# A change to a kernel

A Trainium2 kernel in raw Bass. Each change is traced through the code before it is run; then its result is given, and at the end why.

## The inputs

From the reference program:

~~~python
D_MODEL = 1024
BATCH = 1
SEQ = 256
DEPTH = 1
D_MIX = D_MODEL
SSM_WIDTH = D_MIX // 2
POOL_WIDTH = D_MIX // 4
CONV_WIDTH = D_MIX - SSM_WIDTH - POOL_WIDTH
SSM_GROUP = 16
SSM_GROUPS = SSM_WIDTH // SSM_GROUP
SSM_STATE = 64
STEP_MIN = 1e-3
STEP_MAX = 1e-1
LAMBDA_RE_MAX = -1e-4
POOL_WINDOWS = (2, 4, 8, 16)
POOL_GROUP = POOL_WIDTH // len(POOL_WINDOWS)
CONV_K = 3
IN_WIDTH = SSM_WIDTH + POOL_WIDTH + 3 * CONV_WIDTH
N_EXPERTS = 32
TOP_K = 4
D_EXPERT = D_MODEL
SWIGLU_LIMIT = 7.0
SWIGLU_ALPHA = 1.702
EXPERT_BLOCK = 256
NORM_EPS = 1e-5
kernel_name = 'hymba_s5_pool_shortconv_moe'
_drawn_inputs = setup_inputs
def setup_inputs(seed: int = 0) -> dict:
    key = jax.random.key(seed)
    ks = jax.random.split(key, 28)
    f32 = jnp.float32
    def nrm(k, shape, scale):
        return scale * jax.random.normal(k, shape, f32)
    G, P, H = SSM_GROUPS, SSM_STATE, SSM_GROUP
    return {
        'x': nrm(ks[0], (BATCH, SEQ, D_MODEL), 1.0),
        'norm_mix': 1.0 + nrm(ks[1], (DEPTH, D_MODEL), 0.02),
        'w_in': nrm(ks[2], (DEPTH, D_MODEL, IN_WIDTH), D_MODEL ** -0.5),
        'ssm_lam_re': -0.5 + nrm(ks[3], (DEPTH, G, P), 0.01),
        'ssm_lam_im': math.pi * jnp.arange(P, dtype=f32) + nrm(ks[4], (DEPTH, G, P), 0.01),
        'ssm_b_re': nrm(ks[5], (DEPTH, G, P, H), (2 * H) ** -0.5),
        'ssm_b_im': nrm(ks[6], (DEPTH, G, P, H), (2 * H) ** -0.5),
        'ssm_c_re': nrm(ks[7], (DEPTH, G, H, P), (2 * P) ** -0.5),
        'ssm_c_im': nrm(ks[8], (DEPTH, G, H, P), (2 * P) ** -0.5),
        'ssm_d': nrm(ks[9], (DEPTH, SSM_WIDTH), 1.0),
        'ssm_log_step': jax.random.uniform(ks[10], (DEPTH, G), f32, math.log(STEP_MIN), math.log(STEP_MAX)),
        'ssm_w_glu': nrm(ks[11], (DEPTH, SSM_WIDTH, SSM_WIDTH), SSM_WIDTH ** -0.5),
        'ssm_b_glu': nrm(ks[12], (DEPTH, SSM_WIDTH), 0.02),
        'pool_w': nrm(ks[13], (DEPTH, len(POOL_WINDOWS), POOL_GROUP, POOL_GROUP), POOL_GROUP ** -0.5),
        'pool_scale': 1.0 + nrm(ks[14], (DEPTH, POOL_WIDTH), 0.1),
        'conv_w': nrm(ks[15], (DEPTH, CONV_K, CONV_WIDTH), CONV_K ** -0.5),
        'branch_norm': 1.0 + nrm(ks[16], (DEPTH, D_MIX), 0.02),
        'w_out': nrm(ks[17], (DEPTH, D_MIX, D_MODEL), D_MIX ** -0.5),
        'norm_ffn': 1.0 + nrm(ks[18], (DEPTH, D_MODEL), 0.02),
        'router_w': nrm(ks[19], (DEPTH, D_MODEL, N_EXPERTS), D_MODEL ** -0.5),
        'router_b': nrm(ks[20], (DEPTH, N_EXPERTS), 0.01),
        'w_gate_up': nrm(ks[21], (DEPTH, N_EXPERTS, D_MODEL, 2 * D_EXPERT), D_MODEL ** -0.5),
        'b_gate_up': nrm(ks[22], (DEPTH, N_EXPERTS, 2 * D_EXPERT), 0.02),
        'w_down': nrm(ks[23], (DEPTH, N_EXPERTS, D_EXPERT, D_MODEL), D_EXPERT ** -0.5),
        'b_down': nrm(ks[24], (DEPTH, N_EXPERTS, D_MODEL), 0.02),
        'final_norm': 1.0 + nrm(ks[25], (D_MODEL,), 0.02),
    }
def setup_inputs(seed=0):
    import zlib
    import numpy as np
    out = dict(_drawn_inputs(seed))
    spreads = {}
    factors = {'ssm_lam_re': 8.0,
     'ssm_b_glu': 5.025,
     'router_b': 3.367,
     'b_gate_up': 6.834,
     'b_down': 7.831,
     'final_norm': 2.804}
    for name, (base, spread) in spreads.items():
        noise = np.random.default_rng([zlib.crc32(name.encode()), seed]).standard_normal(out[name].shape)
        drawn = base * np.exp(spread * noise) if base else spread * noise
        out[name] = __import__('jax').numpy.asarray(drawn.astype(out[name].dtype))
    for name, factor in factors.items():
        out[name] = (out[name] * factor).astype(out[name].dtype)
    return out
~~~

## The kernel

This version passes the check below. Parts that the changes do not touch are left out, as marked.

~~~python
import math
from contextlib import ExitStack
import numpy as np
import concourse.bass as bass
from concourse import mybir
F32 = mybir.dt.float32
I32 = mybir.dt.int32
ALU = mybir.AluOpType
ACT = mybir.ActivationFunctionType
AX_X = mybir.AxisListType.X
P = 128
TOK = 256
D = 1024
NT = TOK // P
NK = D // P
G, ST, H = 32, 64, 16
# ... lines 17 to 19 left out
NE = 32
TOPK = 4
FE = 1024
SLOTS = 64
ROUNDS = TOK // SLOTS
PAIRS = NE // 2
PADT = 16
WINDOWS = (2, 4, 8, 16)
# ... lines 28 to 34 stand in the diff
C_ID, C_ONE, C_SU, C_D32, C_D16, C_IOTA, C_RC, C_END = 0, 128, 256, 384, 416, 432, 496, 1008
V_NM, V_BN, V_BG, V_PS, V_CW, V_NF, V_DS, V_RB, V_PW, V_RW, V_END = 0, 8, 16, 20, 22, 28, 36, 40, 72, 328, 584
S_LR, S_LI, S_LS, S_BR, S_BI, S_CR, S_CI, S_KR, S_KI, S_END = 0, 16, 32, 48, 304, 560, 816, 1072, 1584, 2096
# ... lines 38 to 42 left out
class Signals:
    def __init__(self, sem):
        self.ld_ssm = sem("ld_ssm")
# ... lines 46 to 51 left out
        self.ld_bias = sem("ld_bias")
# ... lines 53 to 55 left out
        self.unit_used = sem("unit_used")
# ... lines 57 to 67 left out
        self.hc_ready = sem("hc_ready")
        self.proj_full = sem("proj_full")
        self.proj_out = sem("proj_out")
# ... lines 71 to 76 left out
        self.k_full = sem("k_full")
# ... lines 78 to 93 left out
        self.w_out_ready = sem("w_out_ready")
        self.poolmm = sem("poolmm")
        self.raw_pool = sem("raw_pool")
# ... lines 97 to 101 left out
        self.yt_full = sem("yt_full")
# ... lines 103 to 105 left out
        self.z_done = sem("z_done")
# ... lines 107 to 115 left out
        self.xo_full = sem("xo_full")
        self.xo_out = sem("xo_out")
# ... lines 118 to 138 left out
        self.sel_ready = sem("sel_ready")
        self.hot_ready = sem("hot_ready")
        self.scat_ready = sem("scat_ready")
        self.pg_full = sem("pg_full")
        self.pg_free = sem("pg_free")
        self.t_full = sem("t_full")
        self.t_free = sem("t_free")
        self.gu_free = sem("gu_free")
        self.y_free = sem("y_free")
        self.g_ready = sem("g_ready")
# ... lines 149 to 156 stand in the diff
        self.dve_step = sem("dve_step")
# ... lines 158 to 163 stand in the diff
    with ctx:
        def sb(name, n, dt=F32):
# ... lines 166 to 172 stand in the diff
        acc = sb("acc", NT * D)
        xn = sb("xn", NT * D)
        bias = sb("bias", 2 * FE)
        bdn = sb("bdn", D)
        fn = sb("fn", D)
        arena = sb("arena", 15360)
        small = sb("small", 900)
        flag = sb("flag", 1, I32)
        expi = sb("expi", NP, I32)
        ps = ctx.enter_context(nc.psum_tensor("ps", [P, 8, 512], F32))
        def at(buf, off, n):
            return buf[:, off:off + n]
        def r3(ap, a):
            return ap.rearrange("p (a b) -> p a b", a=a)
        def r4(ap, a, b):
            return ap.rearrange("p (a b c) -> p a b c", a=a, b=b)
        ident = at(cst, C_ID, 128)
# ... lines 190 to 193 left out
        iota = at(cst, C_IOTA, SLOTS)
        rcnt = r3(at(cst, C_RC, 512), 2)
        xg = r3(at(arena, 0, 2048), NK)
        raw_pc = r3(at(arena, 0, 1024), 4)
# ... lines 198 to 203 left out
        th2 = r3(at(arena, 7168, 1024), 4)
        raw_s = r3(at(arena, 8192, 1024), 4)
        sq_s = r3(at(arena, 9216, 1024), 4)
        gbt = at(arena, 10240, 4096).rearrange("p (g e r s) -> p g e r s", g=NP, e=2, r=2)
        vbuf = at(arena, 10240, 34 * 32)
        g1, g2, g3, zz = (at(arena, 10240 + 1024 * i, 1024) for i in range(4))
        spf = at(arena, 14336, NC * 32)
        sp = spf.rearrange("p (c r g) -> p c r g", c=NC, r=2)
        xht4 = at(arena, 0, 2048).rearrange("p (k i t) -> p i k t", k=NK, i=NT).rearrange(
# ... lines 213 to 221 stand in the diff
        c_pos = [at(prm, S_CR + 256 * i, 256) for i in range(2)]
        c_neg = [at(acc, 1536 + 256 * i, 256) for i in range(2)]
        vt_sb = at(acc, 0, 1024).rearrange("p (g r e s) -> p g r e s", g=4, r=2, e=2)
        sz = at(acc, 0, 2048).rearrange("p (r g e c) -> p r g e c", r=2, g=NP, e=2)
        xt = r3(xn[:, :], NK)
        pool_p, pool_a, pool_b = (r3(at(xn, 544 * i, 544), 2) for i in range(3))
        pooled, cgs, bgs = (r3(at(bias, 512 * i, 512), 2) for i in range(3))
        u_sb = at(bdn, 0, 1024).rearrange("p (g q c) -> p g q c", g=8, q=4)
        z_sb = at(fn, 0, 1024).rearrange("p (g j h) -> p g j h", g=8, j=L8)
# ... lines 231 to 242 left out
        pw = r4(pow_f, 2, 9)
# ... lines 244 to 246 left out
        epsc = sm(2)
        r1, ss1, sd1 = sm(2), sm(4), sm(2)
        r_cp, r_s = sm(4), sm(2)
        ff_ss, ff_sd, ff_r = sm(2), sm(2), sm(2)
        dsk = r3(sm(64), 4)
# ... lines 252 to 269 stand in the diff
            return ps[:, b, :].rearrange("p (g e r s) -> p g e r s", g=2, e=2, r=2)[:, :, :, r, :]
        def v_src(r):
            return ps[:, 6 + r, :].rearrange("p (g c) -> p g c", c=NC)
        def linker(eng, stepped):
            n = [0]
            def link(ins):
                n[0] += 1
                ins.then_inc(stepped, 1)
# ... lines 278 to 284 stand in the diff
            return ap.rearrange("p (k j c) -> p k j c", k=k, j=L8)
        w_in_k, w_out_k, w_glu_k = (w.rearrange("(k p) f -> p k f", p=P) for w in (w_in, w_out, w_glu))
        front = [(w_in_k[:, 4 * i:4 * i + 4, 0:512], 4) for i in range(2)]
# ... lines 288 to 291 left out
        assert len(front) == FRONT_UNITS
        block = ctx.enter_context(nc.Block())
        @block.sync
        def _(sync):
            for i in range(2):
                sync.dma_start(at(xn, 1024 * i, 1024), x_t[:, 1024 * i:1024 * i + 1024]).then_inc(s.ld_xt[i], 16)
            for n, (src, k) in enumerate(front):
                if n == 2:
                    sync.dma_start(cst[:, :], consts).then_inc(s.ld_cst, 16)
                    sync.dma_start(prm[:, S_CR:S_END], ssm[:, S_CR:S_END]).then_inc(s.ld_cs, 16)
# ... lines 302 to 330 stand in the diff
            tt = nc.gpsimd.tensor_tensor
            pool.wait_ge(s.sq_x, 2)
            link(tt(sqx[:, 0:4], sqx[:, 0:4], sqx[:, 4:8], ALU.add))
# ... lines 334 to 343 left out
            for g0 in (0, n8):
                t3 = tmp_p.rearrange("p (g j h) -> p g j h", g=n8, j=L8)
                for part, (a, b) in enumerate(((c_pos[0], c_neg[1]), (c_neg[0], c_neg[1]))):
# ... lines 347 to 350 left out
                    if (g0, part) == (n8, 1):
                        last.then_inc(s.hc_ready, 1)
                        pool.wait_ge(s.hc_ready, 1)
# ... lines 354 to 356 left out
            pool.wait_ge(s.k_full, 1)
            nc.gpsimd.memset(at(arena, 2048, 4096), 0.0).then_inc(s.toep_zero, 1)
# ... lines 359 to 361 left out
            pool.wait_ge(s.proj_out, 1)
# ... lines 363 to 375 left out
            nc.gpsimd.memset(acc[:, :], 0.0).then_inc(s.sz_zero, 1)
# ... lines 377 to 379 left out
            pool.wait_ge(s.proj_out, 2)
            tt(bgs[:, :, :], bgs[:, :, :], rb_x[:, :].unsqueeze(1).to_broadcast([P, 2, TOK]), ALU.mult)
            pool.wait_ge(s.proj_out, 3)
            tt(cgs[:, :, :], cgs[:, :, :], rr_x.unsqueeze(1).to_broadcast([P, 2, TOK]), ALU.mult).then_inc(s.bc_ready, 1)
# ... lines 384 to 389 left out
            nc.gpsimd.dma_start(bias[0:NE, :], b_gu).then_inc(s.ld_bias, 16)
            nc.gpsimd.dma_start(fn[:, :], fnorm).then_inc(s.ld_fn, 16)
            pool.wait_ge(s.yt_full, 1)
            link(nc.gpsimd.memset(bdn[:, :], 0.0))
            nc.gpsimd.dma_start(bdn[0:NE, :], b_dn).then_inc(s.ld_bdn, 16)
# ... lines 395 to 397 left out
        def _(act):
            link = linker(act, s.act_step)
            A = nc.scalar.activation
            act.dma_start(col[:, 0:V_RB], cols[:, 0:V_RB]).then_inc(s.ld_vec, 16)
            act.dma_start(prm[:, 0:S_CR], ssm[:, 0:S_CR]).then_inc(s.ld_ssm, 16)
            for i in range(2):
# ... lines 404 to 406 left out
                for k in range(4 * i, 4 * i + 4):
                    A(xg[:, k, :], xt[:, k, :], ACT.Copy, scale=at(col, V_NM + k, 1)).then_inc(s.xg_ready, 1)
                A(sqx[:, 4 * i:4 * i + 4, :], xt[:, 4 * i:4 * i + 4, :], ACT.Square).then_inc(s.sq_x, 1)
            act.wait_ge(s.angle, 1)
            A(trig_sc, trig_sc, ACT.Sin).then_inc(s.trig, 1)
            act.wait_ge(s.ss_x, 1)
            act.wait_ge(s.eps_ready, 1)
            A(rb_x[:, :], ps[:, 6, 0:TOK], ACT.Sqrt, bias=epsc[:, 0:1], scale=1.0 / D).then_inc(s.sd_x, 1)
            act.wait_ge(s.unit_used, 2)
            act.wait_ge(s.rcq_ready, 1)
            for j in range(L8):
                src = ps[:, j // 4, (j % 4) * P:(j % 4 + 1) * P].rearrange("p (g h) -> p g h", g=8)
# ... lines 419 to 422 left out
            for k in range(2):
                src = ps[:, 2, k * TOK:(k + 1) * TOK].rearrange("p (j c) -> p j c", j=L8)
                last = A(in_time(pool_p, PADT)[:, k], src, ACT.Copy)
            last.then_inc(s.proj_out, 1)
            act.wait_ge(s.ut_full, 1)
            A(bdn[:, :], ps[:, 6:8, :], ACT.Copy).then_inc(s.u_ready, 1)
            for n in range(4):
                act.wait_ge(s.gbt_full, 2 * n + 1)
                A(gbt[:, 4 * n:4 * n + 4, :, 0, :], ps[:, (0, 4)[n % 2], :].rearrange("p (g e s) -> p g e s", g=4, e=2),
                  ACT.Copy).then_inc(s.gbt_act, 1)
                if n == 1:
                    act.wait_ge(s.k_full, 1)
                    A(k_sb[:, :, :], ps[:, 6, :].rearrange("p (g s) -> p g s", g=4), ACT.Copy).then_inc(s.k_out, 1)
            act.wait_ge(s.kt_full, 1)
            A(kt_sb.rearrange("p (q g s) -> p g q s", q=4, g=4),
              ps[:, 7, :].rearrange("p (g q s) -> p g q s", g=4, q=4), ACT.Copy).then_inc(s.kt_out, 1)
            act.wait_ge(s.vt_full, 1)
            act.wait_ge(s.hc_ready, 1)
# ... lines 441 to 444 left out
            A(vbuf[:, 64:].rearrange("p (c r g) -> p r g c", c=NC, r=2)[:, 0], v_src(0), ACT.Copy).then_inc(s.v_out, 1)
# ... lines 446 to 451 left out
            A(bgs[:, :, :], r3(ps[:, 3, :], 2), ACT.Copy).then_inc(s.proj_out, 1)
            act.wait_ge(landed[6], 16)
            def scale_w_out(k):
                n = 9 + k // 2 if k < 4 else 4 + k // 2
                if k % 2 == 0:
                    act.wait_ge(landed[n], 16)
                w = r3(slot(n), 2)[:, k % 2, :]
                A(w, w, ACT.Copy, scale=at(col, V_BN + k, 1)).then_inc(s.w_out_ready, 1)
# ... lines 460 to 462 left out
            A(cgs[:, :, :], r3(ps[:, 4, :], 2), ACT.Copy).then_inc(s.proj_out, 1)
# ... lines 464 to 466 left out
            act.wait_ge(s.unit_used, 6)
            for k in range(2):
                src = ps[:, 2, k * TOK:(k + 1) * TOK]
                A(sq_cp[:, 1, k], src, ACT.Square, scale=at(col, V_PS + k, 1))
                last = A(raw_pc[:, k, :], src, ACT.Copy, scale=at(col, V_PS + k, 1))
            last.then_inc(s.raw_pool, 1)
            act.wait_ge(s.sz_zero, 1)
            act.wait_ge(s.scan_done, 1)
            A(sz[64:P, :, :, 1, :], sp[64:P].rearrange("p c r g -> p r g c"), ACT.Copy).then_inc(s.sz_ready, 1)
            act.wait_ge(s.raw_conv, 1)
            A(sq_cp[:, 0], raw_pc[:, 2:4, :], ACT.Square).then_inc(s.sq_ready, 1)
            act.wait_ge(s.ss_full, 1)
            A(r_cp, ps[:, 6, 0:4], ACT.Sqrt, bias=epsc[:, 0:1], scale=1.0 / 256).then_inc(s.sd_ready, 1)
            for b in range(2):
                act.wait_ge(s.yt_full, b + 1)
                A(at(g1, 512 * b, 512), ps[:, b, :], ACT.Square).then_inc(s.y_sq, 1)
            for b in range(2):
                act.wait_ge(s.y_in, b + 1)
                A(at(g1, 512 * b, 512), at(g3, 512 * b, 512), ACT.Tanh, scale=GELU_K).then_inc(s.y_th, 1)
            for k in range(4):
                scale_w_out(k)
            for b in range(2):
                act.wait_ge(s.zt_full, b + 1)
                o = zt.rearrange("p (q j c) -> p j q c", q=4, j=L8)[:, 4 * b:4 * b + 4]
                A(o, ps[:, 6 + b, :].rearrange("p (j q c) -> p j q c", j=4, q=4), ACT.Copy, scale=0.5).then_inc(s.zt_out, 1)
            act.wait_ge(s.bgh_ready, 1)
            for k in range(4):
                if k < 2:
                    act.wait_ge(s.glu_full, 2)
                else:
                    act.wait_ge(s.unit_used, 9)
                A(th2[:, k, :], ps[:, k // 2, (k % 2) * TOK:(k % 2 + 1) * TOK], ACT.Tanh, bias=bgh[:, k:k + 1],
                  scale=0.5).then_inc(s.glu_th, 1)
            for b in range(2):
                act.wait_ge(s.raw_s_ready, 2 * b + 2)
                A(sq_s[:, 2 * b:2 * b + 2, :], raw_s[:, 2 * b:2 * b + 2, :], ACT.Square).then_inc(s.sq_s_ready, 1)
            act.wait_ge(s.ss_s_full, 1)
            A(r_s, ps[:, 7, 0:2], ACT.Sqrt, bias=epsc[:, 1:2], scale=1.0 / 512).then_inc(s.sd_s_ready, 1)
            for n in range(4):
                act.wait_ge(s.x1_ready, n + 1)
                A(at(junk, 512 * n, 512), at(acc, 512 * n, 512), ACT.Square, accum_out=ss1[:, n:n + 1]).then_inc(s.x1_ss, 1)
            for i in range(NT):
                act.wait_ge(s.xht_full, 2 * i + 1)
                A(xht4[:, i, 0], r3(ps[:, (0, 6)[i], :], 4), ACT.Copy).then_inc(s.xht_act, 1)
            act.wait_ge(s.x1_var, 1)
            A(sd1, sd1, ACT.Sqrt, bias=epsc[:, 0:1], scale=1.0 / D).then_inc(s.x1_sd, 1)
            act.wait_ge(s.r1_ready, 1)
            for i in range(NT):
                A(r3(xn[:, :], NT)[:, i, :], r3(acc[:, :], NT)[:, i, :], ACT.Copy, scale=r1[:, i:i + 1]).then_inc(s.xn_ready, 1)
            act.wait_ge(s.shifted, 1)
            A(at(rt, 512, 64), at(rt, 448, 64), ACT.Exp).then_inc(s.exped, 1)
            def experts(T):
                act.wait_ge(s.t_full, 3 * T + 1)
                A(scat_t, ps[:, 6, 0:TOK], ACT.Copy).then_inc(s.t_free, 1)
                def tanh(i):
                    act.wait_ge(s.g_ready, 2 * T + i + 1)
                    A(tsb[i], gsb[i], ACT.Tanh, scale=ALPHA / 2).then_inc(s.th_ready, 1)
                def act_out(i):
                    act.wait_ge(s.t_full, 3 * T + i + 2)
# ... lines 526 to 550 stand in the diff
        def _(dve):
# ... lines 552 to 557 stand in the diff
                link(TS(en, x, 1.0 / math.log(2.0), MAGIC, ALU.mult, ALU.add))
                link(TS(en, en, -MAGIC, -126.0, ALU.add, ALU.max))
                TS(expi[:, :], en, 127.0, float(2 ** 23), ALU.add, ALU.mult)
                link(STT(out=ef, in0=en, scalar=-LN2_HI, in1=x, op0=ALU.mult, op1=ALU.add))
                link(STT(out=ef, in0=en, scalar=-LN2_LO, in1=ef, op0=ALU.mult, op1=ALU.add))
                link(TS(eq_, ef, 1.0 / 5040, None, ALU.mult))
                for n in (720, 120, 24, 6, 2, 1):
                    link(STT(out=eq_, in0=eq_, scalar=1.0 / n, in1=ef, op0=ALU.add, op1=ALU.mult))
                link(STT(out=o, in0=eq_, scalar=1.0, in1=expi[:, :].bitcast(F32), op0=ALU.add, op1=ALU.mult))
# ... lines 567 to 578 left out
            TS(cos_arg, cos_arg, -1.0, math.pi / 2, ALU.mult, ALU.add).then_inc(s.angle, 1)
# ... lines 580 to 632 left out
            TS(bgh, at(col, V_BG, 4), 0.5, None, ALU.mult).then_inc(s.bgh_ready, 1)
# ... lines 634 to 656 left out
            dve.wait_ge(s.xg_ready, NK)
# ... lines 658 to 669 left out
            dve.wait_ge(s.hc_ready, 1)
# ... lines 671 to 690 left out
            dve.wait_ge(s.unit_used, 6)
# ... lines 692 to 720 left out
            for b in range(2):
# ... lines 722 to 726 left out
                last.then_inc(s.z_done, 1)
            acc3, xn3 = r3(acc[:, :], NT), r3(xn[:, :], NT)
# ... lines 729 to 731 left out
            dve.wait_ge(s.yt_full, 2)
# ... lines 733 to 736 left out
            for b in (1, 0):
                for n in range(4):
                    dve.wait_ge(s.xo_full, 4 * (1 - b) + n + 1)
                    if b == 0:
                        dve.wait_ge(s.xo_out, n + 1)
                    add_product(n, r_cp[:, 2 * b:2 * b + 2], xn3 if b else acc3).then_inc(s.xo_out, 1)
# ... lines 743 to 752 left out
            dve.wait_ge(s.xo_out, 8)
            for n in range(4):
                if n < 3:
                    dve.wait_ge(s.xo_full, 9 + n)
                else:
                    dve.wait_ge(s.unit_used, FRONT_UNITS)
                add_product(n, r_s, acc3).then_inc(s.x1_ready, 1)
# ... lines 760 to 768 left out
            v.tensor_copy(lgt, ps[:, 2, 0:TOK]).then_inc(s.lt_out, 1)
            lg, gt, eq, cum, msk, v8, sh, ex, ga, ngt, den, mx = (
                at(rt, o, n) for o, n in ((0, 64), (64, 64), (128, 64), (192, 64), (256, 64), (320, 16), (448, 64),
                                          (512, 64), (576, 64), (640, 2), (642, 2), (644, 1)))
            link(v.memset(routes_f, 0.0))
            lg3, gt3, eq3, cum3, msk3, v83, sh3, ex3, ga3 = (r3(a, NT) for a in (lg, gt, eq, cum, msk, v8, sh, ex, ga))
            dve.wait_ge(s.lg_full, NT)
            for i in range(NT):
# ... lines 777 to 783 stand in the diff
            link(last)
            def wide(a):
                return a.to_broadcast([P, NT, NE])
            TT(sh3, lg3, wide(v83[:, :, 0:1]), ALU.subtract).then_inc(s.shifted, 1)
            TT(gt3, lg3, wide(v83[:, :, 3:4]), ALU.is_gt)
            link(TT(eq3, lg3, wide(v83[:, :, 3:4]), ALU.is_equal))
            v.tensor_reduce(ngt, gt3, AX_X, ALU.add)
            for i in range(NT):
                last = v.tensor_tensor_scan(cum3[:, i, :], ones[:, 0:NE], eq3[:, i, :], 0.0, ALU.mult, ALU.add)
# ... lines 793 to 801 left out
            link(TS(den, den, 2.0, None, ALU.mult))
            link(v.reciprocal(den, den))
            TT(ghalf, ex3, wide(den.unsqueeze(2)), ALU.mult)
            dve.wait_ge(s.pos_full, 1)
            link(STT(out=posm, in0=ps[:, 4, 0:64].rearrange("p (i e) -> p i e", i=NT), scalar=1.0, in1=msk3,
                     op0=ALU.add, op1=ALU.mult))
# ... lines 808 to 822 stand in the diff
            def experts(T, t, r):
                pick_bias(t)
                for b in range(2):
                    dve.wait_ge(s.pg_full, 6 * T + b + 1)
                    nf = at(col, V_NF + 4 * b, 4).unsqueeze(2).to_broadcast([P, 4, P])
                    last = TT(xtg[:, 4 * b:4 * b + 4, :], r3(ps[:, b, :], 4), nf, ALU.mult)
                    last.then_inc(s.pg_free, 1)
                for i in range(2):
                    dve.wait_ge(s.unit_used, FRONT_UNITS + PAIR_UNITS * T + 8 * (i + 1))
                    TS(gsb[i], ps[:, 2 + 2 * i, :], LIMIT, None, ALU.min).then_inc(s.g_ready, 1)
                    TS(asb[i], ps[:, 3 + 2 * i, :], LIMIT, -LIMIT, ALU.min, ALU.max).then_inc(s.gu_free, 1)
                    dve.wait_ge(s.th_ready, 2 * T + i + 1)
                    STT(out=hsb[i], in0=tsb[i], scalar=1.0, in1=gsb[i], op0=ALU.add, op1=ALU.mult).then_inc(s.h_ready, 1)
# ... lines 836 to 841 stand in the diff
                    dve.wait_ge(s.pg_full, 6 * T + n + 3)
                    o = acc3[:, i, 512 * h:512 * h + 512]
                    TT(o, ps[:, n % 2, :], o, ALU.add).then_inc(s.pg_free, 1)
            select(0, 0)
            dve.wait_ge(s.count_full, 1)
            v.tensor_reduce(mx, ps[:, 5, 0:NE], AX_X, ALU.max).then_inc(s.gu_free, 2)
# ... lines 848 to 855 stand in the diff
                    dve.wait_ge(s.scat_ready, r * (PAIRS + 1))
# ... lines 857 to 877 stand in the diff
                wu = r3(slot(k // 4), 4)
                for j in range(L8):
                    for q in range(4):
                        last = mm(ps[32 * q:32 * q + 32, j // 4, (j % 4) * P:(j % 4 + 1) * P],
                                  xg[:, k, j * NC:(j + 1) * NC], wu[:, k % 4, q * P:(q + 1) * P],
                                  start=(k == 0 and j % 4 == 0), stop=(k == NK - 1), skip_group_check=True)
                if k % 4 == 3:
                    last.then_inc(s.unit_used, 1)
                if k == 2:
# ... lines 887 to 892 stand in the diff
                        wait_unit(2 + k // 2)
                        last = mm(ps[:, 2 + n, (f % 2) * TOK:(f % 2 + 1) * TOK],
                                  r3(slot(2 + k // 2), 2)[:, k % 2, f * P:(f + 1) * P], xg[:, k, :],
                                  start=(k == 0), stop=(k == NK - 1))
                if n < 3:
                    last.then_inc(s.proj_full, 1)
                else:
                    last.then_inc(s.unit_used, 4)
# ... lines 901 to 927 left out
            last.then_inc(s.k_full, 1)
# ... lines 929 to 952 left out
            pe.wait_ge(s.proj_out, 1)
            for k in range(2):
                last = mm(ps[:, 2, k * TOK:(k + 1) * TOK], at(col, V_PW + k * P, P), in_time(pooled)[:, k],
# ... lines 956 to 958 left out
            pe.wait_ge(s.toep_moved, 16 * L8)
            for b in range(2):
                for g in range(4 * b, 4 * b + 4):
# ... lines 962 to 967 stand in the diff
                    for r in range(2):
                        for q in range(4):
                            pair = 4 * q + g // 2
                            last = mm(ps[32 * q:32 * q + 32, b, (g % 4) * P:(g % 4 + 1) * P], sz[:, r, pair, g % 2, :],
                                      hc[r][:, pair * P:(pair + 1) * P], start=False, stop=(r == 1),
                                      skip_group_check=True)
                last.then_inc(s.yt_full, 1)
            pe.wait_ge(s.sq_added, 1)
            pe.wait_ge(s.v_out, 2)
            for n in range(4):
# ... lines 978 to 987 stand in the diff
                    if b == 0:
                        pe.wait_ge(s.sd_ready, 1)
                    for j in range(4 * b, 4 * b + 4):
# ... lines 991 to 1008 stand in the diff
                for k in range(4):
                    last = mm(ps[:, o // 2, (o % 2) * TOK:(o % 2 + 1) * TOK], r3(slot(8), 4)[:, k, o * P:(o + 1) * P],
# ... lines 1011 to 1013 left out
                else:
                    last.then_inc(s.unit_used, 3)
            for k in range(4):
                pe.wait_ge(s.raw_s_ready, k + 1)
                pe.wait_ge(s.w_out_ready, 5 + k)
# ... lines 1019 to 1023 left out
                for n in range(4):
                    if k == 0:
                        pe.wait_ge(s.xo_out, 5 + n)
                    last = product(n, k, raw_s, k == 0, k == 3)
                    if n == 3 and k % 2 == 1:
                        last.then_inc(s.unit_used, 1)
                    elif k == 3:
                        last.then_inc(s.xo_full, 1)
# ... lines 1032 to 1041 left out
            for k in range(NK):
                pe.wait_ge(s.xht_act if k < 4 else s.xht_dve, 2)
                q = k % 4
                last = mm(ps[32 * q:32 * q + 32, 2, 0:TOK], rwn[:, k, :], xht[:, k, :],
                          start=(k < 4), stop=(k >= 4))
            last.then_inc(s.lt_full, 1)
            pe.wait_ge(s.lt_out, 1)
# ... lines 1049 to 1054 stand in the diff
               skip_group_check=True).then_inc(s.pg_free, 2)
            mm(ps[:, 4, NE:2 * NE], ones, m0, start=False, stop=True, skip_group_check=True).then_inc(s.pos_full, 1)
            mm(ps[:, 5, 0:NE], ones, m0, start=True, stop=False).then_inc(s.t_free, 1)
# ... lines 1058 to 1099 stand in the diff
                    for k in range(4):
# ... lines 1101 to 1134 stand in the diff
    import concourse.bacc as bacc
    from concourse.bass_utils import run_bass_kernel_spmd
    f = np.float32
    xp = np.asarray(x)[0].reshape(NC, L8, D).transpose(1, 0, 2).reshape(TOK, D)
    x_tok = np.ascontiguousarray(xp.reshape(NT, P, D).transpose(1, 0, 2)).reshape(P, NT * D)
    x_t = np.ascontiguousarray(xp.T.reshape(NK, P, TOK).transpose(1, 0, 2)).reshape(P, NK * TOK)
# ... lines 1141 to 1159 left out
    ds = np.asarray(ssm_d)[0].reshape(4, 4, 2, H).transpose(0, 2, 3, 1).reshape(P, 4)
# ... lines 1161 to 1199 left out
~~~

## The check

Each version is built for the chip and then run in the instruction-level simulator with its race detector on. The run must end, and the outputs must be finite and agree with the reference within bounds. A version can fail by a data race, a semaphore race, a deadlock, NaN or inf, wrong values, a read of memory that it has not written, or a refusal by the build. The simulator fills memory that was never written with NaN and refuses most reads of bytes that still belong to an earlier tile.

## Change 1, to the kernel above

~~~diff
--- before.py
+++ after.py
@@ -28,7 +28,8 @@
 EPS = 1e-5
 LIMIT, ALPHA = 7.0, 1.702
 LAMBDA_RE_MAX = -1e-4
-RING = 12
+RING = 16
+OWN_SLOTS = 12
 UNIT = 2048
 FRONT_UNITS = 11
 PAIR_UNITS = 24
@@ -149,8 +150,8 @@
         self.th_ready = sem("th_ready")
         self.h_ready = sem("h_ready")
         self.act_ready = sem("act_ready")
-        self.moe_done = sem("moe_done")
         self.fin_ss = sem("fin_ss")
+        self.sqrt_loaded = sem("sqrt_loaded")
         self.fin_sd = sem("fin_sd")
         self.fin_y = sem("fin_y")
         self.stored = sem("stored")
@@ -158,6 +159,7 @@
         self.act_step = sem("act_step")
         self.pool_step = sem("pool_step")
         self.eps_ready = sem("eps_ready")
+        self.bias_zero = sem("bias_zero")
         self.bgh_ready = sem("bgh_ready")
 def build_program(nc, x_tok, x_t, consts, cols, ssm, w_in, w_glu, w_out, b_gu, w_gu, w_dn, b_dn, fnorm, out):
     ctx = ExitStack()
@@ -166,7 +168,7 @@
             return ctx.enter_context(nc.sbuf_tensor(name, [P, n], dt))
         def sem(name):
             return ctx.enter_context(nc.semaphore(name))
-        ring = sb("ring", RING * UNIT)
+        ring = sb("ring", OWN_SLOTS * UNIT)
         cst = sb("cst", C_END)
         col = sb("col", V_END)
         prm = sb("prm", S_END)
@@ -213,9 +215,9 @@
             "p i (h k) t -> p i h k t", h=2)
         xht = r3(at(arena, 0, 2048), NK)
         rwn = r3(at(arena, 14336, 256), NK)
-        lgt = at(arena, 2048, 256)
-        rt = at(arena, 2560, 1024)
-        junk = at(arena, 3584, 2048)
+        lgt = at(arena, 12288, 256)
+        rt = at(arena, 12544, 648)
+        junk = at(arena, 6144, 2048)
         sqx = r3(acc[:, :], NK)
         tmp_p = at(acc, 0, 1024)
         bbar = [at(acc, 1024 + 256 * i, 256) for i in range(2)]
@@ -252,18 +254,18 @@
         li = at(prm, S_LI, 16)
         rb_x = sb("rb_x_sb", TOK)
         rr_x = at(xn, 1632, 256)
-        xtg = r3(at(arena, 4608, 1024), NK)
-        gsb, tsb, asb, hsb = ([at(arena, 5632 + 1024 * j + 512 * i, 512) for i in range(2)] for j in range(4))
-        act_t = [at(arena, 9728 + 512 * i, 512) for i in range(2)]
-        ysb = at(arena, 10752, 1024)
-        sel = r3(at(arena, 11776, 256), NT)
-        scat = r3(at(arena, 12032, 256), NT)
-        scat_t = at(arena, 12288, 256)
-        onehot = r3(at(arena, 12544, 128), 2)
-        routes_f = at(arena, 12672, 2 * NT * (NE + 2))
+        xtg = r3(at(arena, 0, 1024), NK)
+        act_t = [at(arena, 1024 + 512 * i, 512) for i in range(2)]
+        gsb, tsb, asb, hsb = ([at(arena, 6144 + 1024 * j + 512 * i, 512) for i in range(2)] for j in range(4))
+        ysb = at(arena, 13328, 1024)
+        sel = r4(at(arena, 14352, 256), NT, 2)
+        scat = r4(at(arena, 14608, 256), NT, 2)
+        scat_t = at(arena, 14864, 256)
+        onehot = r3(at(arena, 15120, 128), 2)
+        routes_f = at(arena, 13192, 2 * NT * (NE + 2))
         routes = r4(routes_f, 2, NT)
         posm, ghalf = (routes[:, i, :, 0:NE] for i in range(2))
-        now = r4(at(arena, 12816, 8), 2, 2)
+        now = r4(at(arena, 15248, 8), 2, 2)
         s = Signals(sem)
         landed = [sem(f"landed{i}") for i in range(RING)]
         def vt_src(b, r):
@@ -278,7 +280,10 @@
                 eng.wait_ge(stepped, n[0])
             return link
         def slot(n):
-            return at(ring, (n % RING) * UNIT, UNIT)
+            i = n % RING
+            if i < OWN_SLOTS:
+                return at(ring, i * UNIT, UNIT)
+            return (at(prm, 0, UNIT), at(arena, 2048, UNIT), at(arena, 4096, UNIT), at(arena, 10240, UNIT))[i - OWN_SLOTS]
         def in_time(ap, pad=0):
             return ap[:, :, pad:pad + TOK].rearrange("p k (c j) -> p k j c", j=L8)
         def in_jc(ap, k):
@@ -302,29 +307,40 @@
                 if n == 6:
                     sync.dma_start(col[:, V_RB:V_END], cols[:, V_RB:V_END]).then_inc(s.ld_col, 16)
                 sync.dma_start(r3(slot(n), k), src).then_inc(landed[n % RING], 16)
-            def stream(T, t):
+            def stream(N, t, p):
                 for u in range(PAIR_UNITS):
-                    n = FRONT_UNITS + u
-                    sync.wait_ge(s.unit_used, T * PAIR_UNITS + max(u, 1))
+                    n = FRONT_UNITS + PAIR_UNITS * p + u
+                    sync.wait_ge(s.unit_used, N * 2 * PAIR_UNITS + max(n - RING + 1, 1))
+                    if n == OWN_SLOTS:
+                        sync.wait_ge(s.hc_ready, 1)
+                        sync.wait_ge(s.k_full, 1)
+                    elif n == OWN_SLOTS + 1:
+                        sync.wait_ge(s.yt_full, 1)
+                    elif n == OWN_SLOTS + 3:
+                        sync.wait_ge(s.z_done, 2)
                     if u < 16:
-                        src = w_gu[bass.ds(t * 2 + u // 8, 1), (u % 8) * P:(u % 8 + 1) * P, :]
+                        src = w_gu[bass.ds(t * 4 + (2 * p + u // 8), 1), (u % 8) * P:(u % 8 + 1) * P, :]
                         dst, src = slot(n), src.rearrange("e p f -> p (e f)")
                     else:
-                        src = w_dn[bass.ds(t * 2 + (u - 16) // 4, 1), (u % 4) * 256:(u % 4 + 1) * 256, :]
+                        src = w_dn[bass.ds(t * 4 + (2 * p + (u - 16) // 4), 1), (u % 4) * 256:(u % 4 + 1) * 256, :]
                         dst, src = r3(slot(n), 2), src.rearrange("e (k p) f -> p (e k) f", p=P)
                     sync.dma_start(dst, src).then_inc(landed[n % RING], 16)
-            with sync.Fori(0, PAIRS) as t:
-                stream(t, t)
+            with sync.Fori(0, PAIRS // 2) as t:
+                for p in range(2):
+                    stream(t, t, p)
             sync.wait_ge(s.flag_ready, 1)
             more = sync.value_load(flag[0:1, 0:1], min_val=0, max_val=1)
             with sync.If(more > 0):
                 with sync.Fori(1, ROUNDS) as r:
-                    with sync.Fori(0, PAIRS) as t:
-                        stream(r * PAIRS + t, t)
+                    with sync.Fori(0, PAIRS // 2) as t:
+                        for p in range(2):
+                            stream(r * (PAIRS // 2) + t, t, p)
             for i in range(NT):
-                sync.wait_ge(s.fin_y, i + 1)
-                sync.dma_start(out[:, i, :], r3(acc[:, :], NT)[:, i, :]).then_inc(s.stored, 16)
-            sync.wait_ge(s.stored, 16 * NT)
+                for h in range(2):
+                    sync.wait_ge(s.fin_y, 2 * i + h + 1)
+                    sync.dma_start(out[:, i, 512 * h:512 * h + 512],
+                                   at(acc, 1024 * i + 512 * h, 512)).then_inc(s.stored, 16)
+            sync.wait_ge(s.stored, 16 * 2 * NT)
         @block.gpsimd
         def _(pool):
             link = linker(pool, s.pool_step)
@@ -526,25 +542,27 @@
                     A(act_t[i], ps[:, 6, :], ACT.Copy).then_inc(s.t_free, 1)
                 def y_out(i):
                     act.wait_ge(s.unit_used, FRONT_UNITS + PAIR_UNITS * T + 16 + 4 * (i + 1))
-                    for h in range(2):
-                        last = A(ysb[64 * i:64 * i + 64, 512 * h:512 * h + 512], ps[64 * h:64 * h + 64, 7, :], ACT.Copy)
-                    last.then_inc(s.y_free, 1)
+                    A(ysb[64 * i:64 * i + 64, 0:512], ps[0:64, 7, :], ACT.Copy).then_inc(s.y_free, 1)
                 tanh(0)
                 act_out(0)
                 tanh(1)
                 y_out(0)
                 act_out(1)
                 y_out(1)
-            with act.Fori(0, PAIRS) as t:
-                experts(t)
+            with act.Fori(0, PAIRS // 2) as t:
+                for p in range(2):
+                    experts(t * 2 + p)
             more = act.value_load(flag[0:1, 0:1], min_val=0, max_val=1)
             with act.If(more > 0):
                 with act.Fori(1, ROUNDS) as r:
-                    with act.Fori(0, PAIRS) as t:
-                        experts(r * PAIRS + t)
-            act.wait_ge(s.moe_done, 1)
+                    with act.Fori(0, PAIRS // 2) as t:
+                        for p in range(2):
+                            experts(r * PAIRS + t * 2 + p)
+            A(ff_sd, epsc, ACT.Sqrt).then_inc(s.sqrt_loaded, 1)
+            act.wait_ge(s.sqrt_loaded, 1)
             for i in range(NT):
-                A(at(arena, 1024 * i, 1024), r3(acc[:, :], NT)[:, i, :], ACT.Square, accum_out=ff_ss[:, i:i + 1]).then_inc(s.fin_ss, 1)
+                act.wait_ge(s.pg_free, more * (6 * PAIRS * (ROUNDS - 1)) + (6 * PAIRS + 2 * i))
+                A(at(arena, 6144 + 1024 * i, 1024), r3(acc[:, :], NT)[:, i, :], ACT.Square, accum_out=ff_ss[:, i:i + 1]).then_inc(s.fin_ss, 1)
                 act.wait_ge(s.fin_ss, i + 1)
                 A(ff_sd[:, i:i + 1], ff_ss[:, i:i + 1], ACT.Sqrt, bias=epsc[:, 0:1], scale=1.0 / D).then_inc(s.fin_sd, 1)
         @block.vector
@@ -552,6 +570,7 @@
             link = linker(dve, s.dve_step)
             v = nc.vector
             TT, TS, STT = v.tensor_tensor, v.tensor_scalar, v.scalar_tensor_tensor
+            v.memset(at(bias, 0, 512), 0.0).then_inc(s.bias_zero, 1)
             v.memset(epsc[:, 0:1], EPS)
             v.memset(epsc[:, 1:2], 4 * EPS).then_inc(s.eps_ready, 1)
             def exp(o, x):
@@ -777,7 +796,7 @@
                 last = STT(out=lg3[:, i, :], in0=ps[:, 3, i * NE:(i + 1) * NE], scalar=r1[:, i:i + 1],
                            in1=at(col, V_RB, NE), op0=ALU.mult, op1=ALU.add)
                 if i == 0:
-                    last.then_inc(s.y_free, 1)
+                    last.then_inc(s.y_free, 2)
             link(last)
             for i in range(NT):
                 last = v.max(v83[:, i, :], lg3[:, i, :])
@@ -808,15 +827,11 @@
             def select(N, t):
                 v.tensor_copy(now[:, :], routes[:, :, :, bass.ds(t * 2, 2)]).then_inc(s.now_ready, 1)
                 dve.wait_ge(s.now_ready, N + 1)
-                for n in range(8):
-                    i, e, o = n // 2 % 2, n % 2, slice(64 * (n % 2), 64 * (n % 2) + 64)
-                    place, gate = now[:, 0, i, e:e + 1], now[:, 1, i, e:e + 1]
-                    if n < 4:
-                        last = TS(sel[:, i, o], iota, place, None, ALU.is_equal)
-                    else:
-                        last = TS(scat[:, i, o], iota, place, gate, ALU.is_equal, ALU.mult)
-                    if n % 4 == 3:
-                        last.then_inc(s.sel_ready if n == 3 else s.scat_ready, 1)
+                place, gate = (now[:, j].unsqueeze(3).to_broadcast([P, NT, 2, SLOTS]) for j in range(2))
+                number = iota.unsqueeze(1).unsqueeze(1).to_broadcast([P, NT, 2, SLOTS])
+                TT(sel[:, :, :, :], number, place, ALU.is_equal).then_inc(s.sel_ready, 1)
+                dve.wait_ge(s.sel_ready, N + 1)
+                TT(scat[:, :, :, :], sel[:, :, :, :], gate, ALU.mult).then_inc(s.scat_ready, 1)
             def pick_bias(t):
                 v.tensor_copy(onehot[:, :, :], ident[:, bass.ds(t * 2, 2)].unsqueeze(2).to_broadcast(
                     [P, 2, SLOTS])).then_inc(s.hot_ready, 1)
@@ -836,6 +851,9 @@
                     dve.wait_ge(s.h_ready, 2 * T + i + 1)
                     STT(out=asb[i], in0=asb[i], scalar=1.0, in1=hsb[i], op0=ALU.add, op1=ALU.mult).then_inc(s.act_ready, 1)
                 select(T + r + 1, t + 1)
+                for i in range(2):
+                    dve.wait_ge(s.unit_used, FRONT_UNITS + PAIR_UNITS * T + 16 + 4 * (i + 1))
+                    v.tensor_copy(ysb[64 * i:64 * i + 64, 512:1024], ps[64:P, 7, :]).then_inc(s.y_free, 1)
                 dve.wait_ge(s.pg_free, 6 * T + 4)
                 for n in range(4):
                     i, h = n // 2, n % 2
@@ -848,8 +866,9 @@
             dve.wait_ge(s.gu_free, 2)
             TS(flag[:, :], mx, float(SLOTS), None, ALU.is_gt).then_inc(s.flag_ready, 1)
             dve.wait_ge(s.flag_ready, 1)
-            with dve.Fori(0, PAIRS) as t:
-                experts(t, t, 0)
+            with dve.Fori(0, PAIRS // 2) as t:
+                for p in range(2):
+                    experts(t * 2 + p, t * 2 + p, 0)
             more = dve.value_load(flag[0:1, 0:1], min_val=0, max_val=1)
             with dve.If(more > 0):
                 with dve.Fori(1, ROUNDS) as r:
@@ -857,21 +876,28 @@
                     TS(posm, posm, float(-SLOTS), None, ALU.add).then_inc(s.moved, 1)
                     dve.wait_ge(s.moved, r)
                     select(r * (PAIRS + 1), 0)
-                    with dve.Fori(0, PAIRS) as t:
-                        experts(r * PAIRS + t, t, r)
-            v.memset(ff_r, 0.0).then_inc(s.moe_done, 1)
-            dve.wait_ge(s.moe_done, 1)
+                    with dve.Fori(0, PAIRS // 2) as t:
+                        for p in range(2):
+                            experts(r * PAIRS + t * 2 + p, t * 2 + p, r)
             dve.wait_ge(s.ld_fn, 16)
+            dve.wait_ge(s.pg_free, more * (6 * PAIRS * (ROUNDS - 1)) + (6 * PAIRS + 2))
             for i in range(NT):
                 dve.wait_ge(s.fin_sd, i + 1)
                 link(v.reciprocal(ff_r[:, i:i + 1], ff_sd[:, i:i + 1]))
-                STT(out=acc3[:, i, :], in0=acc3[:, i, :], scalar=ff_r[:, i:i + 1], in1=fn[:, :], op0=ALU.mult,
-                    op1=ALU.mult).then_inc(s.fin_y, 1)
+                for h in range(2):
+                    o = slice(512 * h, 512 * h + 512)
+                    STT(out=acc3[:, i, o], in0=acc3[:, i, o], scalar=ff_r[:, i:i + 1], in1=fn[:, o], op0=ALU.mult,
+                        op1=ALU.mult).then_inc(s.fin_y, 1)
         @block.tensor
         def _(pe):
             mm = nc.tensor.matmul
             def wait_unit(n):
                 pe.wait_ge(landed[n % RING], 16)
+            def keep_busy(bank, n):
+                for _ in range(n):
+                    mm(ps[:, bank, :], at(bias, 0, 128), at(bias, 0, 512), start=True, stop=True)
+            pe.wait_ge(s.bias_zero, 1)
+            keep_busy(7, 5)
             for k in range(NK):
                 wait_unit(k // 4)
                 pe.wait_ge(s.xg_ready, k + 1)
@@ -887,6 +913,13 @@
                     pe.wait_ge(s.ld_cst, 16)
                     pe.wait_ge(s.sq_sum, 1)
                     mm(ps[:, 6, 0:TOK], ones, sqx[:, 0, :], start=True, stop=True).then_inc(s.ss_x, 1)
+            def product(n, k, raw, first, last_):
+                unit = 9 + k // 2 if k < 4 else 4 + k // 2
+                return mm(ps[:, 2 + n, :], raw[:, k % 4, (n // 2) * P:(n // 2 + 1) * P],
+                          r3(slot(unit), 2)[:, k % 2, (n % 2) * 512:(n % 2) * 512 + 512], start=first, stop=last_)
+            def branch_product(n, b):
+                product(n, 4 + 2 * b, raw_pc, True, False)
+                product(n, 5 + 2 * b, raw_pc, False, True).then_inc(s.xo_full, 1)
             def project(n):
                 for f in range(2 * n, 2 * n + 2):
                     for k in range(NK):
@@ -962,6 +995,11 @@
                     for q in range(4):
                         mm(ps[32 * q:32 * q + 32, b, (g % 4) * P:(g % 4 + 1) * P], u_sb[:, g, q, :],
                            toep[:, :, 8 * q + g, :], start=(g % 4 == 0), stop=False, skip_group_check=True)
+            pe.wait_ge(s.raw_pool, 1)
+            pe.wait_ge(s.w_out_ready, 2)
+            pe.wait_ge(s.proj_out, 3)
+            for n in range(3):
+                branch_product(n, 0)
             pe.wait_ge(s.sz_ready, 2)
             for b in range(2):
                 for g in range(4 * b, 4 * b + 4):
@@ -978,10 +1016,6 @@
                 last = mm(ps[:, 6, n:n + 1], sq_cp[:, n // 2, 0, (n % 2) * P:(n % 2 + 1) * P], ones[:, 0:1],
                           start=True, stop=True)
             last.then_inc(s.ss_full, 1)
-            def product(n, k, raw, first, last_):
-                unit = 9 + k // 2 if k < 4 else 4 + k // 2
-                return mm(ps[:, 2 + n, :], raw[:, k % 4, (n // 2) * P:(n // 2 + 1) * P],
-                          r3(slot(unit), 2)[:, k % 2, (n % 2) * 512:(n % 2) * 512 + 512], start=first, stop=last_)
             def transpose_z():
                 for b in range(2):
                     pe.wait_ge(s.z_done, 2)
@@ -991,18 +1025,14 @@
                         last = nc.tensor.transpose(ps[:, 6 + b, (j % 4) * P:(j % 4 + 1) * P], zz[:, j * P:(j + 1) * P],
                                                    ident)
                     last.then_inc(s.zt_full, 1)
-            pe.wait_ge(s.raw_pool, 1)
             pe.wait_ge(s.raw_conv, 1)
+            branch_product(3, 0)
             pe.wait_ge(s.w_out_ready, 4)
-            pe.wait_ge(s.proj_out, 3)
-            for b in range(2):
-                if b == 1:
+            for n in range(4):
+                if n == 3:
                     transpose_z()
-                for n in range(4):
-                    if b == 1:
-                        pe.wait_ge(s.xo_out, n + 1)
-                    product(n, 4 + 2 * b, raw_pc, True, False)
-                    product(n, 5 + 2 * b, raw_pc, False, True).then_inc(s.xo_full, 1)
+                pe.wait_ge(s.xo_out, n + 1)
+                branch_product(n, 1)
             pe.wait_ge(s.zt_out, 2)
             wait_unit(8)
             for o in range(4):
@@ -1049,6 +1079,8 @@
             for i in range(NT):
                 mm(ps[:, 3, i * NE:(i + 1) * NE], lgt[:, i * P:(i + 1) * P], diag32, start=True,
                    stop=True).then_inc(s.lg_full, 1)
+            pe.wait_ge(s.ld_bias, 16)
+            keep_busy(5, 3)
             pe.wait_ge(s.mask_ready, 1)
             m01, m0, m1 = at(rt, 256, 64), at(rt, 256, 32), at(rt, 288, 32)
             mm(ps[:, 4, 0:2 * NE], below, m01, start=True, stop=False,
@@ -1058,42 +1090,43 @@
             mm(ps[:, 5, 0:NE], ones, m1, start=False, stop=True).then_inc(s.count_full, 1)
             pe.wait_ge(s.xn_ready, NT)
             pe.wait_ge(s.bdn_ready, 1)
-            pe.wait_ge(s.ld_bias, 16)
-            def arrived(T, u):
-                n = FRONT_UNITS + u
-                pe.wait_ge(landed[n % RING], (T * 2 + n // RING + 1) * 16)
-            def experts(T, r):
+            def arrived(N, n):
+                pe.wait_ge(landed[n % RING], (N * (2 * PAIR_UNITS // RING) + n // RING + 1) * 16)
+            def experts(T, r, N, p):
                 pe.wait_ge(s.sel_ready, T + r + 1)
                 for b in range(2):
                     pe.wait_ge(s.pg_free, 6 * T + b + 1)
                     for k in range(4 * b, 4 * b + 4):
                         for i in range(NT):
                             last = mm(ps[:, b, (k % 4) * P:(k % 4 + 1) * P], r3(xn[:, :], NT)[:, i, k * P:(k + 1) * P],
-                                      sel[:, i, :], start=(i == 0), stop=(i == NT - 1))
+                                      sel[:, i].rearrange("p e c -> p (e c)"),
+                                      start=(i == 0), stop=(i == NT - 1))
                     last.then_inc(s.pg_full, 1)
                 pe.wait_ge(s.scat_ready, T + r + 1)
                 pe.wait_ge(s.t_free, 3 * T + 1)
                 for i in range(NT):
-                    last = nc.tensor.transpose(ps[:, 6, i * P:(i + 1) * P], scat[:, i, :], ident)
+                    last = nc.tensor.transpose(ps[:, 6, i * P:(i + 1) * P], scat[:, i].rearrange("p e c -> p (e c)"), ident)
                 last.then_inc(s.t_full, 1)
                 for e in range(2):
                     if e == 0:
-                        pe.wait_ge(s.hot_ready, T + 1)
                         pe.wait_ge(s.pg_free, 6 * T + 4)
                     pe.wait_ge(s.gu_free, 2 * T + e + 1)
-                    for b in range(2):
-                        for h in range(2):
-                            mm(ps[64 * h:64 * h + 64, 2 + 2 * e + b, :], onehot[:, e, :],
-                               bias[:, FE * b + 512 * h:FE * b + 512 * h + 512], start=True, stop=False)
                     for k in range(NK):
-                        n = FRONT_UNITS + NK * e + k
-                        arrived(T, NK * e + k)
+                        n = FRONT_UNITS + PAIR_UNITS * p + NK * e + k
+                        arrived(N, n)
                         for b in range(2):
                             for h in range(2):
                                 last = mm(ps[64 * h:64 * h + 64, 2 + 2 * e + b, :], xtg[:, k, 64 * e:64 * e + 64],
                                           slot(n)[:, FE * b + 512 * h:FE * b + 512 * h + 512],
-                                          start=False, stop=(k == NK - 1))
+                                          start=(k == 0), stop=(k == NK - 1))
                         last.then_inc(s.unit_used, 1)
+                        if k == 0:
+                            if e == 0:
+                                pe.wait_ge(s.hot_ready, T + 1)
+                            for b in range(2):
+                                for h in range(2):
+                                    mm(ps[64 * h:64 * h + 64, 2 + 2 * e + b, :], onehot[:, e, :],
+                                       bias[:, FE * b + 512 * h:FE * b + 512 * h + 512], start=False, stop=False)
                 for e in range(2):
                     pe.wait_ge(s.act_ready, 2 * T + e + 1)
                     pe.wait_ge(s.t_free, 3 * T + e + 2)
@@ -1101,34 +1134,36 @@
                         last = nc.tensor.transpose(ps[:, 6, k * P:(k + 1) * P], asb[e][:, k * P:(k + 1) * P], ident)
                     last.then_inc(s.t_full, 1)
                     pe.wait_ge(s.t_free, 3 * T + e + 3)
-                    pe.wait_ge(s.y_free, 2 * T + e + 1)
+                    pe.wait_ge(s.y_free, 4 * T + 2 * e + 2)
                     for h in range(2):
                         mm(ps[64 * h:64 * h + 64, 7, :], onehot[:, e, :], bdn[:, 512 * h:512 * h + 512],
                            start=True, stop=False)
                     for v in range(4):
-                        u = 16 + 4 * e + v
-                        arrived(T, u)
+                        n = FRONT_UNITS + PAIR_UNITS * p + 16 + 4 * e + v
+                        arrived(N, n)
                         for m in range(2):
                             kf = 2 * v + m
                             for h in range(2):
                                 last = mm(ps[64 * h:64 * h + 64, 7, :],
                                           act_t[e][:, (kf % 4) * P + (kf // 4) * 64:(kf % 4) * P + (kf // 4) * 64 + 64],
-                                          r3(slot(FRONT_UNITS + u), 2)[:, m, 512 * h:512 * h + 512],
+                                          r3(slot(n), 2)[:, m, 512 * h:512 * h + 512],
                                           start=False, stop=(kf == 7))
                         last.then_inc(s.unit_used, 1)
-                pe.wait_ge(s.y_free, 2 * T + 3)
+                pe.wait_ge(s.y_free, 4 * T + 6)
                 for n in range(4):
                     i, h = n // 2, n % 2
                     pe.wait_ge(s.pg_free, 6 * T + n + 3)
                     mm(ps[:, n % 2, :], scat_t[:, i * P:(i + 1) * P], ysb[:, 512 * h:512 * h + 512],
                        start=True, stop=True).then_inc(s.pg_full, 1)
-            with pe.Fori(0, PAIRS) as t:
-                experts(t, 0)
+            with pe.Fori(0, PAIRS // 2) as t:
+                for p in range(2):
+                    experts(t * 2 + p, 0, t, p)
             more = pe.value_load(flag[0:1, 0:1], min_val=0, max_val=1)
             with pe.If(more > 0):
                 with pe.Fori(1, ROUNDS) as r:
-                    with pe.Fori(0, PAIRS) as t:
-                        experts(r * PAIRS + t, r)
+                    with pe.Fori(0, PAIRS // 2) as t:
+                        for p in range(2):
+                            experts(r * PAIRS + t * 2 + p, r, r * (PAIRS // 2) + t, p)
 def kernel(x, norm_mix, w_in, ssm_lam_re, ssm_lam_im, ssm_b_re, ssm_b_im, ssm_c_re, ssm_c_im,
            ssm_d, ssm_log_step, ssm_w_glu, ssm_b_glu, pool_w, pool_scale, conv_w, branch_norm,
            w_out, norm_ffn, router_w, router_b, w_gate_up, b_gate_up, w_down, b_down, final_norm):
~~~

### Trace

1. Hunks in order.
- Constants: RING 16, OWN_SLOTS 12.
- Semaphores: `moe_done` goes; `sqrt_loaded` and `bias_zero` come.
- `ring` keeps 12 slots. `slot` maps 12 to 15 onto prm 0:2048 and arena 2048:4096, 4096:6144 and 10240:12288.
- lgt, rt, junk, xtg, act_t, gsb to hsb, ysb, sel, scat, scat_t, onehot, routes and now move inside arena.
- `stream` takes two pairs per trip with new waits. Output goes in four DMAs.
- ACT copies half of bank 7, DVE the other half. `y_free` counts double.
- ACT has an early Sqrt and `pg_free` waits.
- DVE: bias memset, four-dimensional `select`, final in halves.
- PE: `keep_busy` on banks 7 and 5, products moved earlier, expert bias after k=0, `arrived` by N.

2. Do ring counts agree? Units per trip are 48, a multiple of 16, so slots repeat. `arrived` wants (3N + n//16 + 1)*16. Slot 0 gets unit 0, then n=16, 32, 48: counts 1 to 4. With N=1, n=16 wants 5. Slot 11 gets n=11, 27, 43: counts 1, 2, 3, then 4. The last trip ends at n=58, slot 10, wanting 3N+4, and the front gave that slot its first. All agree.

3. Can a load overwrite a slot in use? The wait is 48N + max(n-15, 1). At n=16, N=0 it is 1, and unit 0 has been used. At n=22 (slot 6) it is 7, which arrives only with the gate group's `unit_used, 3`, after both branch products. n=25 wants 10, after the k=1 products. For N=1, n=11 wants 49 where 44 would do. PE reaches 49 on units up to global 58, all issued by trip 0. There is neither overwrite nor cycle, and each slot has one load in flight.

4. Slot 12 over prm: n=12 waits `hc_ready` and `k_full`. Pool's last hc instruction, which reads c_pos in prm, raises `hc_ready`. Other readers of the ssm table are partly in left-out lines, so a later reader there cannot be excluded. Nothing printed reads prm after those signals.

5. Slots 13 and 14 over the Toeplitz area 2048:6144: `yt_full` 1 comes from a matmul after the toep loops for both b. Matmuls complete in program order, so every toep read is over. Slot 14 inherits the wait. Old users lgt, rt, junk and xtg have left this range.

6. Slot 15 over g1 and g2: n=15 waits `z_done` 2. ACT squares and tanh feed DVE's z, and DVE raises `z_done` last. vbuf is older still. zz starts at 13312, outside. The place of zt is left out; it is unmoved, and the range 6144:7168 has no other printed name before th2.

7. Does the new packing overlap? lgt ends 12544, rt ends 13192 (highest use 645 of 648), routes take 136 to 13328, ysb ends 14352, sel 14608, scat 14864, scat_t 15120, onehot 15248, now 15256, below 15360. rwn at 14336:14592 shares bytes with ysb and sel; its last reader raises `lt_full`, and DVE runs `select` long after that. xtg and act_t cover xht, whose logits matmuls are also over. junk 6144:8192 covers th2, used before `x1_ready`. gsb to hsb reuse 6144:10240 after raw_s has been consumed.

8. First `keep_busy(7, 5)`: reads bias 0:512, written on all 128 partitions by the memset that raises `bias_zero`. The output is one bank and the operands are [P,128] and [P,512]. pooled later overwrites bias behind `proj_full` and `proj_out`. Second: bank 5 held product n=3, read by DVE before `lt_out`, which PE has passed. `ld_bias` precedes it, and the passing expert matmul read all partitions of bias. The count group restarts bank 5 with start=True.

9. Early products: banks 2, 3, 4. `raw_pool` closes ACT's reads of bank 2; `proj_out` 3 closes banks 3 and 4. k=4,5 use unit 6, and `w_out_ready` 2 covers them if the left-out calls go 4, 5, 6, 7, as the wait 5+k for the first four suggests. Bank 5 waits for `raw_conv`. ACT reaches `raw_pool` before its own `sz_ready`, which PE needed here anyway. Could moving `transpose_z` to n=3 lock? DVE finishes z before the adds, and the adds for xo_full 1 to 4 need only branch 0. The n=3 product then gives xo_full 8. No printed cycle.

10. `y_free`: initial 2, then ACT and DVE one each per expert. PE wants 4T+2, 4T+4, 4T+6. T=0: 2; 4 after both copies of i=0; 6 after i=1. T=1 starts at 6; T=15 ends at 66. No i=1 copy can run before PE's second expert, so the count has one meaning. ACT reads bank 7 partitions 0:64 while DVE reads 64:128. The Trainium skill's PSUM page says different quadrants of one bank may be accessed together, so this is not a collision. ysb halves are disjoint columns. DVE's next write follows its wait for pg_full 6T+6.

11. `select`: now[:, j] is [P,2,2], made [P,2,2,64]. iota repeats over the same shape. Three free dimensions, all SBUF, same start partition. The column 64e+c matches the old halves, and scat equals equality times gate. scat reads sel after `sel_ready` N+1. Select of t+1=16 reads columns 32:34, cleared by the routes memset. Old scat's transposes precede the `unit_used` that DVE has awaited.

12. Expert bias after k=0: start=True at k=0 writes each 64-partition half over 512 columns, then onehot adds with start=False, and k=7 stops. Halves cover different quadrants, so neither clears the other's bits. `hot_ready` T+1 precedes the first onehot read; DVE raises it at the head of `experts` without needing PE's k=0.

13. Final: pg_free starts at 2. In the last pair it is 2+90+2=94 after xtg, 96 after tile 0, 98 after tile 1. ACT waits 96 and 98; with more rounds 288 is added, 384 = 2+378+4. Correct. ACT's scratch at 6144 covers gsb and tsb, whose DVE reads precede those adds. The early Sqrt writes ff_sd and is awaited. DVE scales tile i after `fin_sd` i+1, when ACT has read the tile. fin_y gives 1 to 4 in order, and `stored` wants 64 from four DMAs. The removed memset of ff_r is covered by each reciprocal.

14. Weighing: no printed line leads to a fault. The riskiest new access is the DMA into slot 13, closed by `sync.wait_ge(s.yt_full, 1)`. The residue is unseen readers of prm or of arena 10240:12288, which would show as a race. The forecast is a pass.

Verdict before the run: it passes the check (chance of passing: 80 in 100).

### Result

The version passed the check.

## Why change 1 passed

A near version failed with a data race:

~~~text
RaceCondition: Single-core race (core 0)
WRITE(small) without proper synchronization with prior op READ(small) which is PE instruction #5, but this WRITE is only synchronized with PE instructions through #0.
Prior Instruction I-2197 :  PE Matmult out=[dt.float32@ps_set+3584:[[4096, 128], [1, 512]]] in=[dt.float32@small_set:[[900, 128], [1, 512]], dt.float32@small_set:[[900, 128], [1, 128]]] start_tensor_calc=True stop_tensor_calc=True tile_size=(128, 128) tile_position=(0, 0) 
[cut]
~~~

From that version to this one:

~~~diff
--- before.py
+++ after.py
@@ -160,5 +160,5 @@
         self.pool_step = sem("pool_step")
         self.eps_ready = sem("eps_ready")
-        self.small_zero = sem("small_zero")
+        self.bias_zero = sem("bias_zero")
         self.bgh_ready = sem("bgh_ready")
 def build_program(nc, x_tok, x_t, consts, cols, ssm, w_in, w_glu, w_out, b_gu, w_gu, w_dn, b_dn, fnorm, out):
@@ -571,6 +571,5 @@
             v = nc.vector
             TT, TS, STT = v.tensor_tensor, v.tensor_scalar, v.scalar_tensor_tensor
-            v.memset(small[:, :], 0.0).then_inc(s.small_zero, 1)
-            dve.wait_ge(s.small_zero, 1)
+            v.memset(at(bias, 0, 512), 0.0).then_inc(s.bias_zero, 1)
             v.memset(epsc[:, 0:1], EPS)
             v.memset(epsc[:, 1:2], 4 * EPS).then_inc(s.eps_ready, 1)
@@ -897,6 +896,6 @@
             def keep_busy(bank, n):
                 for _ in range(n):
-                    mm(ps[:, bank, :], at(small, 0, 128), at(small, 0, 512), start=True, stop=True)
-            pe.wait_ge(s.small_zero, 1)
+                    mm(ps[:, bank, :], at(bias, 0, 128), at(bias, 0, 512), start=True, stop=True)
+            pe.wait_ge(s.bias_zero, 1)
             keep_busy(7, 5)
             for k in range(NK):
@@ -1081,4 +1080,5 @@
                 mm(ps[:, 3, i * NE:(i + 1) * NE], lgt[:, i * P:(i + 1) * P], diag32, start=True,
                    stop=True).then_inc(s.lg_full, 1)
+            pe.wait_ge(s.ld_bias, 16)
             keep_busy(5, 3)
             pe.wait_ge(s.mask_ready, 1)
@@ -1091,5 +1091,4 @@
             pe.wait_ge(s.xn_ready, NT)
             pe.wait_ge(s.bdn_ready, 1)
-            pe.wait_ge(s.ld_bias, 16)
             def arrived(N, n):
                 pe.wait_ge(landed[n % RING], (N * (2 * PAIR_UNITS // RING) + n // RING + 1) * 16)
~~~

The easy place to break was the operand of `keep_busy`. Its matmuls run at PE's start, so whoever next writes the bytes they read must be ordered after them. The rule, from the message, is that a write needs synchronization with a prior read on another engine.

The near version read `at(small, 0, 512)`. Its message names a PE matmul into `ps_set+3584`, which is 7*512, bank 7, so `keep_busy(7, 5)`; the unordered access is a WRITE(small), synchronized with PE only through #0. The writer is cut. It is likely one of DVE's early writes into the part of `small` that the matmuls read, which waits for no matmul.

The passing version reads `at(bias, 0, 512)`, filled before `bias_zero`. The next printed tenant is `pooled`. Its writer is left out, likely on Pool after `pool.wait_ge(s.proj_out, 1)`. ACT raises that after copying bank 2, which PE filled after the busy matmuls, and matmuls complete in program order (the skill's PSUM page).

The second call, on bank 5, now reads bytes that a DMA fills, so `pe.wait_ge(s.ld_bias, 16)` moved in front of `keep_busy(5, 3)`. No run shows the version without that move.

On a chip. No chip run of this version is shown, and a pass in the simulator leaves that open.

The trace in hindsight. The forecast was right. Step 8 decided it: it names the memset, the later overwrite by `pooled` behind `proj_full` and `proj_out`, and `ld_bias` before the second call. Step 14 ranked slot 13 riskier.

Step 4 is false in "Pool's last hc instruction, which reads c_pos in prm": `hc_ready` comes at `(n8, 1)`, whose pair is `(c_neg[0], c_neg[1])`, both in acc. The `c_pos[0]` pair belongs to part 0, earlier on Pool, so the wait still covers it.

Steps 4, 6 and 9 rested on left-out lines: other prm readers, the place of zt, and the order of the `scale_w_out` calls. Step 8's writer of `pooled` is left out too. The pass settles the race doubts of step 14 in the simulator only.

To carry over. When dummy matmuls are added at a kernel's start, check the next writer of every byte they read, not only the first: it must wait, directly or through another engine, on something PE raises once they are complete (on the last of them, a later matmul or a drain, not on a bare trailing nop). When nothing orders them before a DMA that fills the bytes they read, as with `keep_busy(5, 3)` here, a wait that covers the DMA, directly or through another engine, must come before them.
